# A change to a kernel

A Trainium2 kernel in raw Bass. Each change is traced through the code before it is run; then its result is given, and at the end why.

## The inputs

From the reference program:

~~~python
D_MODEL = 2048
BATCH = 1
SEQ = 512
DEPTH = 1
DEC_BATCH = 8
DEC_SEQ = 4
PAST_LEN = 4096
PAGE_SIZE = 128
D_MIX = D_MODEL
D_GLA = D_MIX // 2
GLA_HEADS = 4
GLA_DK = D_GLA // 2 // GLA_HEADS
GLA_DV = D_GLA // GLA_HEADS
GLA_RANK = 16
GLA_TAU = 16.0
GLA_CHUNK = 64
D_CONV = D_MIX // 4
CONV_W = 3
D_CM = D_MIX // 4
CM_HEADS = 4
CM_HD = D_CM // CM_HEADS
CM_CHUNK = 128
D_FF = ((8 * D_MODEL + 3 * 256 - 1) // (3 * 256)) * 256
EPS = 1e-6
IN_SIZES = (GLA_HEADS * GLA_DK, GLA_HEADS * GLA_DK, D_GLA, D_GLA, GLA_RANK,
            D_CONV, D_CONV, D_CONV, D_CM, D_CM)
D_IN = sum(IN_SIZES)
kernel_name = "hybrid_gla_shortconv_chunkmlp_step"
_drawn_inputs = setup_inputs
def setup_inputs(seed: int = 0) -> dict:
    key = jax.random.key(seed)
    ks = jax.random.split(key, 24)
    nrm = lambda k, s: jax.random.normal(k, s, dtype=jnp.float32)
    return {
        "x_prompt": nrm(ks[0], (BATCH, SEQ, D_MODEL)),
        "x_sample": nrm(ks[1], (DEC_BATCH, DEC_SEQ, D_MODEL)),
        "state_gla": nrm(ks[2], (DEPTH, DEC_BATCH, GLA_HEADS, GLA_DK, GLA_DV)),
        "state_conv": nrm(ks[3], (DEPTH, DEC_BATCH, CONV_W - 1, D_CONV)),
        "norm1_g": 1.0 + 0.05 * nrm(ks[4], (DEPTH, D_MODEL)),
        "w_in": nrm(ks[5], (DEPTH, D_MODEL, D_IN)) * D_MODEL ** -0.5,
        "w_a2": nrm(ks[6], (DEPTH, GLA_RANK, GLA_HEADS * GLA_DK)) * GLA_RANK ** -0.5,
        "b_a": 0.1 * nrm(ks[7], (DEPTH, GLA_HEADS * GLA_DK)),
        "gla_g": 1.0 + 0.05 * nrm(ks[8], (DEPTH, D_GLA)),
        "conv_w": nrm(ks[9], (DEPTH, CONV_W, D_CONV)) * CONV_W ** -0.5,
        "conv_b": 0.01 * nrm(ks[10], (DEPTH, D_CONV)),
        "cm_ln_g": 1.0 + 0.05 * nrm(ks[11], (DEPTH, D_CM)),
        "cm_ln_b": 0.01 * nrm(ks[12], (DEPTH, D_CM)),
        "cm_ws": 0.1 * nrm(ks[13], (DEPTH, CM_HEADS, CM_CHUNK, CM_CHUNK)),
        "cm_bs": 1.0 + 0.1 * nrm(ks[14], (DEPTH, CM_HEADS, CM_CHUNK)),
        "w_out": nrm(ks[15], (DEPTH, D_MIX, D_MODEL)) * D_MIX ** -0.5,
        "norm2_g": 1.0 + 0.05 * nrm(ks[16], (DEPTH, D_MODEL)),
        "w_gate": nrm(ks[17], (DEPTH, D_MODEL, D_FF)) * D_MODEL ** -0.5,
        "w_up": nrm(ks[18], (DEPTH, D_MODEL, D_FF)) * D_MODEL ** -0.5,
        "w_down": nrm(ks[19], (DEPTH, D_FF, D_MODEL)) * D_FF ** -0.5,
        "final_g": 1.0 + 0.05 * nrm(ks[20], (D_MODEL,)),
    }
def setup_inputs(seed=0):
    import zlib
    import numpy as np
    out = dict(_drawn_inputs(seed))
    spreads = {}
    factors = {'gla_g': 3.239, 'conv_b': 8.0, 'cm_ln_b': 5.759, 'cm_bs': 3.194, 'norm2_g': 2.826}
    for name, (base, spread) in spreads.items():
        noise = np.random.default_rng([zlib.crc32(name.encode()), seed]).standard_normal(out[name].shape)
        drawn = base * np.exp(spread * noise) if base else spread * noise
        out[name] = __import__('jax').numpy.asarray(drawn.astype(out[name].dtype))
    for name, factor in factors.items():
        out[name] = (out[name] * factor).astype(out[name].dtype)
    return out
~~~

## The kernel

This version passes the check below. Parts that the changes do not touch are left out, as marked.

~~~python
import math
from contextlib import ExitStack
import concourse.bass as bass
from concourse import mybir
F32 = mybir.dt.float32
F32R = mybir.dt.float32r
I32 = mybir.dt.int32
ALU = mybir.AluOpType
ACT = mybir.ActivationFunctionType
P = 128
D = 2048
KT = D // P
TP = 512
DB, DS = 8, 4
TS = DB * DS
T = TP + TS
QB = P + DS
TH = T // 2
HEADS, DK, DV, RANK = 4, 128, 256, 16
CHUNK = 64
KZ = 6 * RANK + 2
NCHUNK = TP // CHUNK
PAIRS = NCHUNK // 2
DFF = 5632
FT = DFF // P
EPS = 1e-6
T_Q, T_CV, T_CONV, T_CU, T_R, N_IN = 1, 17, 21, 33, 37, 39
HK = KT // 2
CH = HK * P
RING = 4
SHIFT = 4
BACKWARD = (2, 5)
RAW = 2
NP = 7
NR = 3
NQ = NR + 6
HQ = 6
Q_ORDER = (0, 1, 2, 3, 4, None, 5, 6)
NPQ = len(Q_ORDER)
C_Q = 10
C_T = C_Q + NPQ * NQ
C_OUT = C_T + 2 * (N_IN - T_CV)
MIX_SINGLE_AT = C_OUT - 6
HP = HK // 2
PAIRS_H = (3, 3, 4, 4, 4, 4)
PAIR_AT = tuple(sum(PAIRS_H[:c]) for c in range(len(PAIRS_H)))
NCH = len(PAIRS_H)
BATCHES = KT // 4
C_B = C_OUT + NP * BATCHES
C_ST = C_B + KT
NS = FT + NCH * BATCHES
HID_FORM = (0, 3, 6, 1, 4, 2, 5)
TAIL = NS - BATCHES
C11, C22, C12, C21 = range(4)
PARTS = ((0, 1), (1, 1), (0, 0), (1, 0))
HELD = TAIL - 1
HELD_ORDER = (0, 1, 2, 5, 4)
LAST_ORDER = HELD_ORDER + (3, 3, 6, 6)
T_OF = (0, 3, 1, 2)
T_LAST = HK - 1
MIX_ORDER = list(range(4, 12)) + list(range(12, KT)) + list(range(4))
HEAD_ORDER = (2, 3, 1, 0)
# ... lines 63 to 73 stand in the diff
ON_AT = tuple(C_T + i for i in (31, 32.5, 34, 35.5))
R_AT = C_T + 36
Z_BANK = (0, 1, 2, 3, 3)
WARM = 14
NV_OUT = 10
SPLIT_AT = {1: 2, 7: 3, 11: 4, 15: 5}
V_G1, V_G2, V_GF, V_GLA, V_CW, V_CB, V_LG, V_LB, NV = 0, 16, 32, 48, 56, 68, 72, 76, 80
A_KINDS = ("var1", "vt", "z", "b", "mu", "var_cm", "vvt", "p", "s", "on")
V_KINDS = A_KINDS + ("kdt", "zc", "qs")
def has_part(kinds, piece):
    return piece[0] in kinds and (kinds is V_KINDS or piece[0] != "s" or piece[1] == 1)
def mixer_plan():
    plan = {}
    for kind, places in (("var1", (VAR1_AT,)), ("z", Z_AT), ("b", B_AT), ("kdt", (KDT_AT,)), ("qs", QS_AT),
                         ("mu", (MU_AT,)), ("var_cm", (VAR_CM_AT,)), ("vvt", (VVT_AT,)), ("zc", ZC_AT), ("vt", VT_AT),
                         ("p", P_AT), ("s", S_AT), ("on", ON_AT)):
        for i, c in enumerate(places):
            plan.setdefault(c, []).append((kind, i))
    order = [piece for c in sorted(plan) for piece in plan[c]]
    return plan, order
def tile_of(c):
    return c // 2 if c < C_Q else T_CV + (c - C_T) // 2
class Count:
    def __init__(self):
        self.n = 0
    def up(self):
        self.n += 1
        return self.n
def build(nc, xT, w_alr, w_in, w_kv, w_kc, w_oa, w_out, w_gu, w_d4, w_d3, vecs, wa2, wm, wsbd, bs, s0, cbuf, ident, tri, maskA, maskS,
          bmask, yT, gla_p, gla_s, conv_o, cmv):
    with ExitStack() as ctx:
        def sb(name, shape, dt=F32):
            return ctx.enter_context(nc.sbuf_tensor(name, shape, dt))
        def sem(name):
            return ctx.enter_context(nc.semaphore(name))
        vec = sb("vec", [P, NV])
        idn = sb("idn", [P, P])
        onesf = sb("onesf", [P, P])
        rstd = sb("rstd", [P, T])
        tmp = sb("tmp", [P, 2, T])
        one = sb("one", [1, 1])
        cst = sb("cst", [P, 4, 2 + 2 * DB])
        w_raw = sb("w_raw", [P, RAW, CH])
        w_hi = sb("w_hi", [P, RING, CH + SHIFT], F32R)[:, :, 0:CH]
        w_lo = sb("w_lo", [P, RING, CH + SHIFT], F32R)[:, :, 0:CH]
        with nc.sbuf_tensor("y_first", [P, 4, HK, TH], F32) as y_first:
            pass
        op_hi = sb("op_hi", [P, KT, T], F32R)
        op_lo = sb("op_lo", [P, KT, T], F32R)
        with ExitStack() as late:
            late.enter_context(nc.sbuf_tensor("trunk_head", [P, 9, T], F32))
            hf_hi = late.enter_context(nc.sbuf_tensor("hf_hi", [P, NP, TH], F32R))
            hf_lo = late.enter_context(nc.sbuf_tensor("hf_lo", [P, NP, TH], F32R))
        trunk = sb("trunk", [P, KT, T])
        with nc.sbuf_tensor("y_second", [P, 4, HK, TH], F32) as y_second:
            pass
        with ExitStack() as late:
            sg_hi = late.enter_context(nc.sbuf_tensor("sg_hi", [P, 3, HK, TH], F32R))
            sg_lo = late.enter_context(nc.sbuf_tensor("sg_lo", [P, 3, HK, TH], F32R))
            hst = late.enter_context(nc.sbuf_tensor("hst", [P, 4, T], F32))
            w_22 = late.enter_context(nc.sbuf_tensor("w_22", [P, CH], F32))
            w_12 = late.enter_context(nc.sbuf_tensor("w_12", [P, CH], F32))
            w_s = late.enter_context(nc.sbuf_tensor("w_s", [P, CH], F32))
        with ExitStack() as late:
            th = late.enter_context(nc.sbuf_tensor("th", [P, 4, HQ, TH], F32R))
            tl = late.enter_context(nc.sbuf_tensor("tl", [P, 4, HQ, TH], F32R))
            alr_b = late.enter_context(nc.sbuf_tensor("alr_b", [P, T], F32))
            kv_22 = late.enter_context(nc.sbuf_tensor("kv_22", [P, HQ * P], F32))
            kv_12 = late.enter_context(nc.sbuf_tensor("kv_12", [P, HQ * P], F32))
            kv_s = late.enter_context(nc.sbuf_tensor("kv_s", [P, HQ * P], F32))
            kv_c = late.enter_context(nc.sbuf_tensor("kv_c", [P, CH], F32))
        with ExitStack() as states:
            s0_hi = states.enter_context(nc.sbuf_tensor("s0_hi", [P, 2, 4 * DV], F32R))
            s0_lo = states.enter_context(nc.sbuf_tensor("s0_lo", [P, 2, 4 * DV], F32R))
        with ExitStack() as late:
            late.enter_context(nc.sbuf_tensor("mix_head", [P, KT, T], F32))
            fa_hi = late.enter_context(nc.sbuf_tensor("fa_hi", [P, 3, HP, TH], F32R))
            fa_lo = late.enter_context(nc.sbuf_tensor("fa_lo", [P, 3, HP, TH], F32R))
        mix = sb("mix", [P, KT, T])
        kd = sb("kd", [P, 4, HEADS * DK])
# ... lines 154 to 254 left out
        post_v = sem("post_v")
# ... lines 256 to 350 left out
        def parts(kinds, piece):
            return sum(has_part(kinds, p) for p in order[:number(piece)])
# ... lines 353 to 411 left out
        def _(sp):
# ... lines 413 to 451 left out
            def store_s0(i):
                sp.wait_ge(post_v, parts(V_KINDS, ("s", i + 2)))
                sp.dma_start(s0_dram(gla_s, i), S0[:, i % 2, :]).then_inc(s0_out[i % 2], 16)
            def load_s0(i, again=0):
# ... lines 456 to 459 left out
                else:
                    sp.wait_ge(chunk_done, C_T)
# ... lines 462 to 496 left out
            for c in range(C_T, C_OUT):
                if c == C_T + 6:
                    sp.wait_ge(chunk_done, C_T)
                    sp.dma_start(wa2s, wa2).then_inc(wa_in, 16)
                if c == C_T + 14:
# ... lines 502 to 504 left out
                if c == C_T + 15:
# ... lines 506 to 513 left out
                if c == P_AT[-1] + 10:
                    sp.wait_ge(post_v, parts(V_KINDS, ("p", PAIRS - 1)))
# ... lines 516 to 526 left out
                if c == C_T:
                    sp.wait_ge(lo_ready, split_q(NPQ * (NQ - 1) + 4))
                    sp.dma_start(w_raw[:, 0, :], w_in[2 * 4]).then_inc(w_landed[0], 16)
                elif c == C_T + 1:
                    sp.wait_ge(s_kv_made, 4 * NQ - 1)
                    sp.dma_start(w_raw[:, 1, :], w_in[2 * 4 + 1]).then_inc(w_landed[1], 16)
                else:
                    load(c, w_in[c - C_T + 2 * 4], c)
# ... lines 535 to 673 left out
            nc.gpsimd.affine_select(out=wsb[:], in_=wsb[:], compare_op=ALU.is_ge, fill=0.0, base=0,
                                    pattern=[[0, 4], [1, TS]], channel_multiplier=-1).then_inc(zeroed, 1)
            for i, a in enumerate((1, 0)):
                pool.wait_ge(factor, i + 1)
                pool.wait_ge(y_scaled, KT + 4 * i)
                for k in range(NV_OUT, KT, 2):
                    y = trunk[:, k:k + 2, a * TH:(a + 1) * TH]
                    nc.gpsimd.tensor_tensor(y_out[a][k // HP][:, k % HP:k % HP + 2, :], y, rstd[:, a * TH:(a + 1) * TH].unsqueeze(1).to_broadcast([P, 2, TH]),
                                            ALU.mult).then_inc(out_p, 1)
        @block.scalar
        def _(act):
            own, took = Count(), Count()
            def chain(ins):
                ins.then_inc(a_own, 1)
                act.wait_ge(a_own, own.up())
            def load_tables(function):
                chain(nc.scalar.activation(one[:], one[:], function))
            def load_log():
                nc.scalar.preload_act_table_set("natural_log_exp_and_others")
            def take():
                act.wait_ge(v_to_a, took.up())
            def split_hi(c, slot):
                act.wait_ge(w_landed[slot % RAW], landed(c, slot))
                if not isinstance(c, int) or c >= 6:
                    act.wait_ge(chunk_done, c - 3)
                nc.scalar.copy(w_hi[:, slot % RING, :], w_raw[:, slot % RAW, :]).then_inc(hi_ready, 1)
            act.dma_start(vec[:], vecs).then_inc(consts_in, 16)
            act.dma_start(w_raw[:, 0, 0:CH // 2], w_in[0][:, 0:CH // 2]).then_inc(first_in, 16)
            act.wait_ge(zeroed, 1)
            load_tables(ACT.Sqrt)
            act.wait_ge(consts_in, 16)
            for k in range(KT):
                if k in (0, 2):
                    act.wait_ge(x_single[k // 2], 16)
                else:
                    act.wait_ge(x_in[k // 2], 16)
                nc.scalar.mul(op_hi[:, k, :], trunk[:, k, :], vec[:, V_G1 + k:V_G1 + k + 1]).then_inc(op_h, 1)
                if k == 0:
                    act.wait_ge(first_in, 16)
                    nc.scalar.copy(w_hi[:, 2, 0:CH // 2], w_raw[:, 0, 0:CH // 2]).then_inc(first_hi, 1)
                elif k == 1:
                    act.wait_ge(alr_w_in, 16)
                    act.wait_ge(zeroed, 3)
                    nc.scalar.copy(alw[:, :, 0:RANK], al_raw.rearrange("p (k m) -> p k m", k=KT)).then_inc(alr_hi, 1)
                    act.wait_ge(w_landed[0], landed(2, 2))
                    nc.scalar.copy(w_hi[:, 2, CH // 2:], w_raw[:, 0, CH // 2:]).then_inc(hi_ready, 1)
                elif k in SPLIT_AT:
                    split_hi(SPLIT_AT[k], SPLIT_AT[k])
            def early(out, src):
                nc.scalar.copy(two(out), src).then_inc(acc_free, 1)
            def t_hi_kv(i):
                at, end = GROUPS[i]
                act.wait_ge(kvt_made, 3 * (i + 1))
                nc.scalar.copy(th[:, :, at:end, :], xg[:, at:end, :, :].rearrange("p i b t -> p b i t")).then_inc(kvt_h, 1)
            act.wait_ge(alr_w, 1)
            for k in range(KT):
                if k >= 2:
                    act.wait_ge(sq_add, k - 1)
                nc.scalar.activation(tmp[:, k % 2, :], trunk[:, k, :], ACT.Square).then_inc(sq_done, 1)
                if k < 2 * HQ:
                    act.wait_ge(op_rdy, k + 1)
                    nc.scalar.mul(trunk[:, k, :], trunk[:, k, :], vec[:, V_G1 + k:V_G1 + k + 1]).then_inc(x_scaled, 1)
                if k == HK:
                    split_hi(6, 6)
                    act.wait_ge(chunk_done, 4)
                    early(alr, g23[0:2 * RANK, :, 0:TH])
                    early(q_first, accv(1))
                if k in (9, 12):
                    split_hi(4 + k // 3, 4 + k // 3)
                if k == 13:
                    act.wait_ge(chunk_done, 6)
                    act.wait_ge(kvt_rdy, 1)
                    early(qT[:, 1, :], accv(2))
                if k in (7, 11):
                    t_hi_kv(k // 4 - 1)
            def split_s0_hi(i):
                act.wait_ge(s0_in[i % 2], 16 * (i // 2 + 1))
                if i >= 2:
                    act.wait_ge(inter, number(("qs", i - 2)))
                if i == 0:
# ... lines 754 to 759 stand in the diff
                for e in range(2):
                    nc.scalar.activation(osq[:, e, :], mix[:, 2 * HEAD_ORDER[h] + e, :], ACT.Square).then_inc(osq_a, 1)
            def post(kind, i):
                if kind in ("z", "var_cm", "on"):
                    load_log()
                act.wait_ge(inter, number((kind, i)))
                last = None
                if kind == "var1":
                    last = nc.scalar.activation(two(rstd[:]), g01[:, :, 0:TH], ACT.Sqrt, bias=EPS, scale=1.0 / D)
                elif kind == "vt":
                    if i:
                        last = nc.scalar.copy(v[:, 4 * i - 2:4 * i, :, :], g23[:].rearrange("p a (j e) -> p a j e", j=4))
                elif kind == "z":
                    js = range(4) if i == 0 else (4,)
                    rows = P if i == 0 else TS
                    for j in js:
                        last = nc.scalar.activation(loga[0:rows, j, :], g[Z_BANK[j]][0:rows, :], ACT.Abs)
                    chain(last)
                    for j in js:
                        last = nc.scalar.activation(loga[0:rows, j, :], loga[0:rows, j, :], ACT.Exp, scale=-1.0)
                    chain(last)
                    for j in js:
                        last = nc.scalar.activation(loga[0:rows, j, :], loga[0:rows, j, :], ACT.Ln, bias=1.0)
                        if j < 3:
                            last.then_inc(a_to_v, 1)
                elif kind == "b":
                    w = 4 * (P if i < 4 else TS)
                    nc.scalar.activation(ex_p[:, 0:w], g[0][:, 0:w], ACT.Exp).then_inc(a_to_v, 1)
                    nc.scalar.activation(ex_n[:, 0:w], g[0][:, 0:w], ACT.Exp, scale=-1.0).then_inc(a_to_v, 1)
                    take()
                    last = nc.scalar.activation(ex_g[:, 0:w], ex_g[:, 0:w], ACT.Exp)
                elif kind == "mu":
                    for h in range(4):
                        take()
                        if h >= 2:
                            act.wait_ge(cm_add, h - 1)
                        last = nc.scalar.activation(cmq[:, h % 2, :], mix[:, 12 + h, :], ACT.Square)
                        if h < 3:
                            last.then_inc(cm_sq, 1)
                elif kind == "var_cm":
                    chain(nc.scalar.activation(two(lnb[:]), g23[:, :, 0:TH], ACT.Ln, bias=EPS, scale=1.0 / (4 * P)))
                    last = nc.scalar.activation(lnb[:], lnb[:], ACT.Exp, scale=-0.5)
                elif kind == "vvt":
                    act.wait_ge(post_v, parts(V_KINDS, ("var_cm", 0)))
                    act.dma_start(cmv, mix[:, 12:16, TP:T]).then_inc(cmv_out, 16)
                    nc.scalar.copy(vvt[:, 2, :], g[2])
                    last = nc.scalar.copy(vvt[:, 3, :], g[3])
                elif kind == "p":
                    last = nc.scalar.copy(mix[:, 0:8, P * i:P * (i + 1)],
                                          g01[:].rearrange("p a (s t) -> p (a s) t", s=4))
                elif kind == "s":
                    if i == 1:
                        nc.scalar.copy(vs4[0:TS, :], vs)
                        nc.scalar.copy(vs4[2 * TS:3 * TS, :], vs).then_inc(a_to_v, 1)
                        last = nc.scalar.copy(mix[:, 0:8, TP:T], g[0][:, 0:8 * TS].rearrange("p (s t) -> p s t", s=8))
                elif kind == "on":
                    chain(nc.scalar.activation(two(orstd), g01[:, :, 0:TH], ACT.Ln, bias=EPS, scale=1.0 / DV))
                    last = nc.scalar.activation(orstd, orstd, ACT.Exp, scale=-0.5)
                if last is None:
                    last = act.nop()
                last.then_inc(post_a, 1)
                if kind == "on" and i < 3:
                    out_squares(i + 1)
            def evac(t):
                if T_CV <= t < T_CONV:
                    take()
                    m = mix[:, 12 + t - T_CV, :]
                    nc.scalar.activation(m, m, ACT.Gelu).then_inc(gelu_done, 1)
                elif t >= T_CU:
                    gate_tile(t - T_CU, ACT.Gelu if t < T_R else ACT.Silu)
            def op_hi_tile(k):
                if k < KT - 2:
                    act.wait_ge(mix_done, k - 3)
                act.wait_ge(chunk_done, C_OUT)
                nc.scalar.copy(op_hi[:, k, :], mix[:, MIX_ORDER[k], :]).then_inc(op_h, 1)
            def mix_single_hi():
                act.wait_ge(mix_done, 4)
                act.wait_ge(front_done, 2 * NR)
                act.wait_ge(post_v, parts(V_KINDS, order[-1]))
                act.wait_ge(inter, number(order[-1]))
# ... lines 840 to 923 left out
            for i in range(4):
# ... lines 925 to 927 left out
                split_hi(C_T + i, C_T + i)
            for c in range(C_T, C_OUT):
# ... lines 930 to 947 left out
                if c == OSQ_AT:
                    act.wait_ge(post_v, parts(V_KINDS, ("p", PAIRS - 1)))
                    act.wait_ge(post_a, parts(A_KINDS, ("p", PAIRS - 1)))
                    out_squares(0)
                split_hi(c + 4, c + 4)
                if c == R_AT:
                    act.wait_ge(r_in, 16)
                    for i in range(2 * NR):
                        nc.scalar.activation(trunk[:, KT - 2 * NR + i, :], trunk[:, KT - 2 * NR + i, :], ACT.Silu)\
# ... lines 957 to 1028 left out
            def silu_gate(q):
                act.wait_ge(gate_in, q + 1)
                nc.scalar.activation(gate, gate, ACT.Silu).then_inc(gate_act, 1)
# ... lines 1032 to 1080 left out
            load_tables(ACT.Sqrt)
# ... lines 1082 to 1129 left out
            for s in range(1, NS - 1):
                for idx in range(NP if s != HELD else len(HELD_ORDER)):
# ... lines 1132 to 1138 left out
                    if s <= FT:
                        if idx == 0 and s >= 3 and s % 2:
                            hidden_t_hi(s - 2)
                        if s == 1 and idx == 1:
                            std()
                            load_tables(ACT.Silu)
# ... lines 1145 to 1194 left out
        def _(pe):
# ... lines 1196 to 1259 left out
            def piece(kind, i):
# ... lines 1261 to 1270 left out
                elif kind == "var_cm":
                    before = order[:number(("mu", 0))]
                elif (kind, i) == ("s", 0):
                    before = order[:number(("var_cm", 0))]
                if (kind, i) == ("zc", 0):
                    pe.wait_ge(post_v, parts(V_KINDS, ("vvt", 0)))
                elif any(p[0] in V_KINDS for p in before):
                    pe.wait_ge(post_v, sum(p[0] in V_KINDS for p in before))
# ... lines 1279 to 1301 left out
                elif kind == "mu":
                    pe.wait_ge(cm_sum, 3)
                    last = ones_product(g23, lnb[:])
                elif kind == "var_cm":
# ... lines 1306 to 1432 left out
            for c in range(C_T, C_OUT):
# ... lines 1434 to 1607 left out
        def _(dve):
# ... lines 1609 to 1722 left out
            def post(kind, i):
                dve.wait_ge(inter, number((kind, i)))
                last = None
                if kind == "var1":
                    dve.wait_ge(post_a, parts(A_KINDS, (kind, i)))
# ... lines 1728 to 1730 left out
                elif kind == "z":
                    for j in (range(4) if i == 0 else (4,)):
# ... lines 1733 to 1735 left out
                        else:
                            dve.wait_ge(post_a, parts(A_KINDS, (kind, i)))
# ... lines 1738 to 1740 left out
                elif kind == "b":
# ... lines 1742 to 1761 left out
                    dve.wait_ge(post_a, parts(A_KINDS, (kind, i)))
# ... lines 1763 to 1770 left out
                        nc.vector.tensor_tensor(heads(ex_g), kT[:, :, tok], heads(ex_g), ALU.mult)
                    last = nc.vector.tensor_tensor(kT[:, :, tok], kT[:, :, tok], heads(ex_n), ALU.mult)
                elif kind == "kdt":
                    chain(kd_out(4))
                    last = nc.vector.tensor_tensor(egp[:, ::2, :], egp[:, ::2, :], egp[:, 1::2, :], ALU.mult)
                elif kind == "mu":
                    for h in range(4):
                        nc.vector.scalar_tensor_tensor(out=two(mix[:, 12 + h, :]), in0=g23[:, :, 0:TH],
                                                       scalar=-1.0 / (4 * P), in1=two(mix[:, 12 + h, :]),
                                                       op0=ALU.mult, op1=ALU.add).then_inc(v_to_a, 1)
                    for h in range(4):
                        if h < 3:
                            dve.wait_ge(cm_sq, h + 1)
                        else:
                            dve.wait_ge(post_a, parts(A_KINDS, (kind, i)))
                        if h == 0:
                            last = nc.vector.tensor_copy(lnb[:], cmq[:, 0, :])
                        else:
                            dve.wait_ge(cm_add, h)
                            last = nc.vector.tensor_tensor(lnb[:], lnb[:], cmq[:, h % 2, :], ALU.add)
                        if h < 3:
                            last.then_inc(cm_add, 1)
                elif kind == "var_cm":
                    dve.wait_ge(post_a, parts(A_KINDS, (kind, i)))
                    for h in range(4):
                        last = nc.vector.scalar_tensor_tensor(out=mix[:, 12 + h, :], in0=mix[:, 12 + h, :],
                                                              scalar=vec[:, V_LG + h:V_LG + h + 1], in1=lnb[:],
                                                              op0=ALU.mult, op1=ALU.mult)
                    chain(last)
                    for h in range(4):
                        last = nc.vector.tensor_scalar(mix[:, 12 + h, :], mix[:, 12 + h, :],
                                                       vec[:, V_LB + h:V_LB + h + 1], None, ALU.add)
                elif kind == "vvt":
                    nc.vector.tensor_copy(vvt[:, 0, :], g[0])
                    last = nc.vector.tensor_copy(vvt[:, 1, :], g[1])
                elif kind == "zc":
                    if i == 0:
                        nc.vector.tensor_copy(vvts[:], g[0][0:TS, :])
                    hs = range(3) if i == 0 else (3,)
                    for h in hs:
                        last = nc.vector.tensor_tensor(
                            mix[:, 12 + h, 0:TP].rearrange("p (j t) -> p j t", j=4),
                            g[(h + 1) % 4].rearrange("p (j t) -> p j t", j=4),
                            bsb[:, h * P:(h + 1) * P].unsqueeze(1).to_broadcast([P, 4, P]), ALU.add)
                    if i == 1:
                        dve.wait_ge(cmv_out, 16)
                        for h in range(4):
                            last = nc.vector.tensor_tensor(
                                mix[:, 12 + h, TP:T].rearrange("p (b t) -> p b t", b=DB),
                                g[1][:, h * TS:(h + 1) * TS].rearrange("p (b t) -> p b t", b=DB),
                                bsb[:, h * P:h * P + DS].unsqueeze(1).to_broadcast([P, DB, DS]), ALU.add)
                elif kind == "vt":
                    if i == 1:
                        nc.vector.tensor_copy(alr_r[2 * RANK:4 * RANK, :], alr)
                        chain(nc.vector.tensor_copy(alr_r[0:2 * RANK, :], alr))
                        nc.vector.memset(f32(alr_r[6 * RANK:KZ, :]), -1.0)
                        nc.vector.tensor_tensor(alr_r[4 * RANK:6 * RANK, :], alr, f32(alr_r[0:2 * RANK, :]),
                                                ALU.subtract)
                    if i == 2:
                        dve.wait_ge(wa_in, 16)
                        dve.wait_ge(mid_in, 16 * 7)
                        chain(nc.vector.tensor_copy(wa2r, wa2s))
                        nc.vector.tensor_tensor(wa2r[2 * RANK:4 * RANK, :], wa2s[2 * RANK:4 * RANK, :],
                                                f32(wa2r[2 * RANK:4 * RANK, :]), ALU.subtract)
                        rows = slice(6 * RANK, KZ)
                        nc.vector.scalar_tensor_tensor(out=wa2r[rows, :], in0=f32(wa2r[rows, :]),
                                                       scalar=idn[rows, KZ - 1:KZ], in1=wa2s[rows, :],
                                                       op0=ALU.mult, op1=ALU.subtract)
                    if i == 0:
                        last = nc.vector.tensor_copy(vs.rearrange("t (a e) -> t a e", a=2), g01[0:TS])
                    else:
                        last = nc.vector.tensor_copy(v[:, 4 * i - 4:4 * i - 2, :, :],
                                                     g01[:].rearrange("p a (j e) -> p a j e", j=4))
                elif kind == "p":
                    for h in range(HEADS):
                        ds = g[2 + h // 2][:, (h % 2) * DV:(h % 2 + 1) * DV]
                        if i == 0:
                            last = nc.vector.tensor_copy(S[:, h, :], ds)
                        else:
                            last = nc.vector.scalar_tensor_tensor(out=S[:, h, :], in0=S[:, h, :],
                                                                  scalar=egp[:, 2 * i, h:h + 1], in1=ds,
                                                                  op0=ALU.mult, op1=ALU.add)
                elif kind == "qs":
                    if i % 2 and i < 7:
                        last = query_blocks(i // 2 + 1)
                    if i == 7:
                        last = nc.vector.tensor_copy(o_tok.rearrange("t (a e) -> t a e", a=2), g01[0:2 * TS])
                elif kind == "s":
                    if i == 0:
                        for r in (0, TS):
                            nc.vector.tensor_copy(ovm[r:r + TS, :].rearrange("s (h t) -> s h t", h=HEADS),
                                                  idn[r:r + TS, r:r + TS].unsqueeze(1).to_broadcast([TS, HEADS, TS]))
                        chain(nc.vector.memset(ATs, 0.0))
                        last = nc.vector.copy_predicated(ATs, mS[2 * TS:], g[2][2 * TS:3 * TS, 0:HEADS * TS])
                    elif i == 1:
                        take()
                        for q in (1, 3):
                            nc.vector.tensor_tensor(vs4[q * TS:(q + 1) * TS, :], vs, f32(vs4[2 * TS:3 * TS, :]),
                                                    ALU.subtract)
                        last = mask_kd(0)
                    else:
                        n = i - 2
                        h, half = n // 2, n % 2
                        dve.wait_ge(s0_in[n % 2], 16 * (4 + n // 2 + 1))
                        if n + 1 < 8:
                            mask_kd(n + 1)
                        for b in range(4):
                            last = nc.vector.scalar_tensor_tensor(
                                out=S0[:, n % 2, b * DV:(b + 1) * DV], in0=S0[:, n % 2, b * DV:(b + 1) * DV],
                                scalar=egs[:, h, 4 * half + b:4 * half + b + 1],
                                in1=g[2 + b // 2][:, (b % 2) * DV:(b % 2 + 1) * DV], op0=ALU.mult, op1=ALU.add)
                elif kind == "on":
                    dve.wait_ge(post_a, parts(A_KINDS, (kind, i)))
                    if i < 3:
                        out_square_sum(i + 1)
                    for e in range(2):
                        m = 2 * HEAD_ORDER[i] + e
                        last = nc.vector.scalar_tensor_tensor(out=mix[:, m, :], in0=mix[:, m, :],
                                                              scalar=vec[:, V_GLA + m:V_GLA + m + 1], in1=orstd,
                                                              op0=ALU.mult, op1=ALU.mult)
                if last is None:
                    last = dve.nop()
                last.then_inc(post_v, 1)
            zpp = zp[:, 0:2 + TP]
            zps = zp[:, 2 + TP:].rearrange("p (b t) -> p b t", b=DB)
            def conv_tile(i):
                nc.vector.tensor_tensor(zpp[:, 2:], tmp[:, 0, 0:TP], tmp[:, 1, 0:TP], ALU.mult)
                nc.vector.tensor_tensor(zps[:, :, 2:], tmp[:, 0, TP:T].rearrange("p (b t) -> p b t", b=DB),
                                        tmp[:, 1, TP:T].rearrange("p (b t) -> p b t", b=DB), ALU.mult)
                chain(nc.vector.tensor_copy(zps[:, :, 0:2], cbs[:, i, :].rearrange("p (b t) -> p b t", b=DB)))
                mp = mix[:, 8 + i, 0:TP]
                ms = mix[:, 8 + i, TP:T].rearrange("p (b t) -> p b t", b=DB)
                for z, m, n in ((zpp, mp, TP), (zps, ms, DS)):
                    def tap(j):
                        return z[:, j:j + n] if n == TP else z[:, :, j:j + n]
                    for j in range(3):
                        w = vec[:, V_CW + 4 * j + i:V_CW + 4 * j + i + 1]
                        if j == 0:
                            chain(nc.vector.tensor_scalar(m, tap(0), w, vec[:, V_CB + i:V_CB + i + 1],
                                                          ALU.mult, ALU.add))
                        else:
                            chain(nc.vector.scalar_tensor_tensor(out=m, in0=tap(j), scalar=w, in1=m,
                                                                 op0=ALU.mult, op1=ALU.add))
                nc.vector.tensor_copy(cst[:, i, 0:2], zpp[:, TP:TP + 2])
                nc.vector.tensor_copy(cst[:, i, 2:].rearrange("p (b t) -> p b t", b=DB), zps[:, :, DS:DS + 2])
            def cm_total(j):
                dve.wait_ge(gelu_done, j)
                if j > 2:
                    dve.wait_ge(cm_sum, j - 2)
                nc.vector.tensor_tensor(lnb[:], mix[:, 12, :] if j == 2 else lnb[:], mix[:, 11 + j, :], ALU.add)\
                    .then_inc(cm_sum, 1)
            def gated(i):
                m = mix[:, 12 + i if i < 4 else i - 4, :]
                dve.wait_ge(silu_r, i + 1)
                nc.vector.tensor_tensor(m, m, tmp[:, i % 2, :], ALU.mult).then_inc(mix_done, 1)
            def evac(t):
                if t < T_CONV:
                    j = t - T_CV
                    normalised(two(mix[:, 12 + j, :]), acc[t % 2])
                    dve.wait_ge(acc_free, t + 1)
                    dve.nop().then_inc(v_to_a, 1)
                    if j >= 2:
                        cm_total(j)
                elif t < T_CU:
                    i, part = divmod(t - T_CONV, 3)
                    if part == 0 and i >= 1:
# ... lines 1937 to 1947 left out
                else:
                    i = t - T_CU
# ... lines 1950 to 2097 left out
            split_lo(C_T, C_T)
# ... lines 2099 to 2104 left out
            split_lo(C_T + 1, C_T + 1)
            kv_outputs(NQ - 1, C12)
            split_lo(C_T + 2, C_T + 2)
            kv_outputs(NQ - 1, C21)
            split_lo(C_T + 3, C_T + 3)
            nc.vector.tensor_tensor(qT[:, 0, :], q_first, rstd[:], ALU.mult)
            nc.vector.tensor_tensor(qT[:, 1:4, :], qT[:, 1:4, :], rstd[:].unsqueeze(1).to_broadcast([P, 3, T]), ALU.mult)
            for c in range(C_T, C_OUT):
                for kind, i in plan.get(c - 0.5, ()):
                    if kind in V_KINDS:
# ... lines 2115 to 2132 left out
                for kind, i in plan.get(c, ()):
                    if kind in V_KINDS:
# ... lines 2135 to 2138 left out
                if c == R_AT + 1:
                    dve.wait_ge(post_v, parts(V_KINDS, ("on", 2)))
# ... lines 2141 to 2525 left out
def kernel(**inputs):
# ... lines 2527 to 2537 left out
    parts, at = [], 0
    for n in (HEADS * DK, HEADS * DK, HEADS * DV, HEADS * DV, RANK, 512, 512, 512, 512, 512):
        parts.append(w[:, at:at + n])
        at += n
    wq, wk, wv, wr, wal, wcb, wcc, wch, wcu, wcv = parts
# ... lines 2543 to 2605 left out
~~~

## The check

Each version is built for the chip and then run in the instruction-level simulator with its race detector on. The run must end, and the outputs must be finite and agree with the reference within bounds. A version can fail by a data race, a semaphore race, a deadlock, NaN or inf, wrong values, a read of memory that it has not written, or a refusal by the build. The simulator fills memory that was never written with NaN and refuses most reads of bytes that still belong to an earlier tile. The race detector takes semaphore waits and drains, with what follows from them, as order. Queue order serves between TensorE's matmuls and transposes, except in the row-tile case below; on another engine it does not order a compute instruction's write after an earlier compute instruction's read, whatever the distance. It also counts as data races, when nothing orders them, two engines on one PSUM bank and 32-partition quadrant, reads included; two matmuls from different row tiles of one tiling mode into one bank and quadrant; and two Pool instructions in which different Q7 cores both read or both write the same 16 partitions, the cores being counted from each operand's start partition. A wait on an engine's compute instruction covers its earlier compute instructions. Most reads of SBUF or PSUM bytes last written under another tensor's name are refused, padding included.

## Change 1, to the kernel above

~~~diff
--- before.py
+++ after.py
@@ -63,11 +63,11 @@
 GROUPS = ((0, 2), (2, 4), (4, 6))
 VAR1_AT = 8
 VT_AT = tuple(C_T + i for i in range(3))
-Z_AT = (C_T + 3, C_T + 7)
-B_AT = tuple(C_T + i for i in (5, 6.5, 8, 9.5, 11))
-KDT_AT = C_T + 12.5
+Z_AT = (C_T + 3, C_T + 6)
+B_AT = tuple(C_T + i for i in (5, 7, 8.5, 10, 11.5))
+KDT_AT = C_T + 13
 QS_AT = tuple(C_T + 14 + i for i in range(8))
-MU_AT, VAR_CM_AT, VVT_AT, ZC_AT = C_T + 16.5, C_T + 18.5, C_T + 23, (C_T + 24, C_T + 25)
+MU_AT, VAR_CM_AT, VVT_AT, ZC_AT = C_T + 17.5, C_T + 19.5, C_T + 23, (C_T + 24, C_T + 25)
 S_AT = (C_T + 20, C_T + 22) + tuple(C_T + i for i in (26.5, 27.5, 28.5, 29.5, 30.5, 32, 33, 34.5))
 P_AT = tuple(C_T + 26 + i for i in range(4))
 OSQ_AT = C_T + 29
@@ -754,6 +754,8 @@
                     act.wait_ge(inter, number(("kdt", 0)))
                 nc.scalar.copy(s0_hi[:, i % 2, :], S0[:, i % 2, :]).then_inc(s0_split_h, 1)
             def gate_tile(i, function):
+                if i == T_R - T_CU:
+                    load_tables(ACT.Silu)
                 take()
                 nc.scalar.activation(tmp[:, i % 2, :], tmp[:, i % 2, :], function).then_inc(silu_r, 1)
             def out_squares(h):
~~~

### Trace

1. The hunks in order.
 - `Z_AT` second place: C_T+7 to C_T+6. It touches g[3] (`Z_BANK[4]`) and loga[0:TS, 4].
 - `B_AT`: (5, 6.5, 8, 9.5, 11) to (5, 7, 8.5, 10, 11.5). It touches g[0], ex_p, ex_n, ex_g, qT and kT.
 - `KDT_AT`: 12.5 to 13. `MU_AT`: 16.5 to 17.5. `VAR_CM_AT`: 18.5 to 19.5. The last two touch g23, lnb and mix[12:16].
 - `gate_tile`: `load_tables(ACT.Silu)` before `take()` at i == 4. It writes `one` and raises a_own by one.

2. Order of pieces, from `mixer_plan`. Old offsets: vt 0,1,2; z0 3; b0 5; b1 6.5; z1 7; b2 8; b3 9.5; b4 11; kdt 12.5; qs0 14, qs1 15, qs2 16, mu 16.5, qs3 17, qs4 18, var_cm 18.5, qs5 19, qs6 and s0 20, qs7 21. New: z0 3; b0 5; z1 6; b1 7; b2 8.5; b3 10; b4 11.5; kdt 13; qs0 to qs3 14..17; mu 17.5; qs4 18; qs5 19; var_cm 19.5; qs6, s0 20. Two swaps result: z1 moves before b1, and mu and var_cm each move one qs later. All counts come from `order`, through `number` and `parts`, so they follow.

3. Half places. The vector loop reads `plan.get(c - 0.5, ())` and `plan.get(c, ())`. Every new place is a multiple of 0.5 from the integer C_T, and 8.5, 11.5, 17.5, 19.5 have the form of the old 6.5 and 9.5. No piece is orphaned. The dictionary keys C_T + 7 and 7.0 compare equal, so key type does not matter.

4. z1 before b1: can bank g[0] or g[3] collide? z1 reads `g[Z_BANK[j]]`, j = 4, bank 3, rows 0:32. z0 used banks 0 to 3, and z1 reuses bank 3 after z0. b0 stood between them before and still does (5 < 6). b1 lies in g[0], another bank. Piece `b` index 4 takes the samples, `w = 4 * (P if i < 4 else TS)`, and needs loga row 4 from z1; z1 at 6 precedes 11.5. That order holds.

5. a_to_v and v_to_a counts. z1 on Activation has j = 4, so `if j < 3` adds no a_to_v. The b pieces give two a_to_v each and one `take()`. The vector side takes in the same `order`, so the swap keeps the streams matched. The TensorE waits `sum(p[0] in V_KINDS for p in before)`; for z and b the `before` lines are left out.

6. mu and TensorE. `mu` covers the ones product into g23, read by `two(mix...)` on vector. Banks 2 and 3 are read by mu's post and rewritten by `var_cm`, whose `before = order[:number(("mu", 0))]` follows. For `s0`, `before = order[:number(("var_cm", 0))]`; s0 writes g[2]. var_cm at 19.5 precedes 20, so this still holds all earlier pieces' reads. Between mu and var_cm now stand qs4 and qs5; formerly qs3 and qs4. Do qs pieces use g23? Vector's `qs` reads only `g01[0:2 * TS]` at i = 7; its accumulation in g01 leaves g23 alone on the printed lines.

7. mu's inputs. `pe.wait_ge(cm_sum, 3)` needs cm_total up to j = 4 and the GELU of T_CV tiles, chunks C_T to C_T+7. A later mu is safer there. Is lnb or mix[12:16] wanted by another before 19.5? `gated` for i < 4 touches mix[12+i] at tiles T_R (offset 32), after zc at 24. vvt at 23 follows var_cm. The consumer `cmv` store waits on `parts(V_KINDS, ("var_cm", 0))`.

8. query_blocks. `if i % 2 and i < 7` runs at qs1, qs3, qs5 on vector; mu formerly preceded qs3 and now follows it. query_blocks and mu share no printed buffer. S0 slot splits wait on `number(("qs", i - 2))`, recomputed.

9. tmp and conv. Conv tiles occupy offsets 8 to 31; `conv_tile` writes mix[8+i] and zp. The mixer pieces touch loga, ex_*, kT. A shift of half a place moves emission relative to these, with no shared printed buffer. Could the later b or kdt deadlock? kdt at 13 precedes qs0 at 14, and `("kdt", 0)` guards split_s0_hi(0). The line placing that split is left out. If Activation meets it at 13 or earlier, its wait on `inter` is for TensorE's kdt. TensorE's kdt needs vector b4 and Activation b4, at 11.5, while the split's place is unseen; a split issued after b4's post closes it.

10. var_cm placement against the ring. At c = 20 vector runs `plan.get(19.5)` first, and Activation's loop is assumed matching. TensorE's piece at 19.5 waits for mu's posts from 17.5; between them are two chunks, as before. SP's only V_KINDS waits in this range are `store_s0` and the `("p", 3)` one, both later.

11. load_tables at i = T_R - T_CU = 4. `chain` raises a_own and waits `own.up()`, so the counter agrees. `one` is [1,1], was initialised before the first `load_tables`, and Silu of a finite value stays finite. T_R tiles then run with `ACT.Silu`. At R_AT (C_T+36) Silu follows over trunk. Tile 4 completes at about chunk C_T+33 and the on pieces at 34 and 35.5 call `load_log()`. Does a missing set then give wrong Silu? The Trainium skill's ScalarE page says a back-end pass places a load before every activation that needs one; `load_tables` is only an early activation. It sits before `take()`, whose increment does not depend on it. Repeated Sqrt and Silu of `one` could not reach NaN: only functions of `load_tables` rewrite it, and Sqrt follows later. Silu of a positive value is positive, so the later Sqrt is defined; Silu of zero is zero.

12. Forecast. Counts follow `order`, the swaps keep banks apart, and the table load is chained. The riskiest access is the g23 write by var_cm and s0 after the shifted mu, closed by `before = order[:number(("mu", 0))]` and its var_cm counterpart. The remaining risk lies in left-out `before` lines for b, z and qs. The version is expected to pass.

Verdict before the run: it passes the check (chance of passing: 77 in 100).

### Result

The version failed with a semaphore race.

~~~text
SemaphoreRace: PE (I-8169) waits for semaphore $130 post_v >= 17, which can be met by DVE (I-17242) (incremented it to 17) and also by DVE (I-17245) (incremented it to 18): on hardware the wait may pass after either.
~~~

## Trying a fix

PE's `var_cm` waits for `order[:number(("mu", 0))]`. Counted from `mixer_plan`, with `var1` first, `mu` is piece 17 and `qs4` is 18. DVE increments to 17 on mu's last vector instruction. Its `post` for `qs4` sets no `last`, so a bare `dve.nop()` raises 18, held only by `inter`, which PE raises before it reaches `var_cm`. The 18 follows neither the wait nor mu's increment. `MU_AT` set this off: formerly `qs3`, with its `query_blocks`, came next. `VAR_CM_AT` makes the same slip: `s0` waits for 20, while the `qs6` nop raises 21. A repair must order every nop's increment after the earlier ones; doing that in `post` covers both and keeps the new places.

~~~diff
--- before.py
+++ after.py
@@ -1892,4 +1892,5 @@
                                                               op0=ALU.mult, op1=ALU.mult)
                 if last is None:
+                    dve.wait_ge(post_v, parts(V_KINDS, (kind, i)) - 1)
                     last = dve.nop()
                 last.then_inc(post_v, 1)
~~~

Every piece counts in `V_KINDS`, so the new wait asks for exactly the posts issued before: 17 at `qs4`, 20 at `qs6`. DVE alone raises `post_v` on the printed lines, and all those posts precede the wait, so it cannot deadlock. The nop and everything behind it then follow the increments that PE counted. The risk left is a second fault in the left-out waits of `z`, `b` or `qs`, whose order also changed. Chance of passing: 85 in 100.

The patched version passed the check.

The pass confirms that holding the nops in `post` satisfies the check at `qs4` and `qs6`; the patched version was not run on a chip. It cures the fault and keeps every line of the change. "A repair must order every nop's increment" asks too much: the printed waits need it only at `qs4` and `qs6`. At `qs4` and `qs6` the new wait gives up DVE's running ahead.

## Why change 1 failed

The rule: for a wait for at least a count, an increment beyond it is safe when it is ordered after the wait, or after the increments that the wait counted. `inter` gives the nop neither.

Before the change no nop stood directly behind a piece whose count TensorE's `var_cm` or `s0` waits for: mu was followed by qs3, and var_cm by qs5, both with `query_blocks` work.

A chip could be harmed. The Trainium skill's PSUM page says that a sequencer nop can increment while earlier engine work is in flight, so TensorE could pass its wait for var_cm while mu's last add into `lnb` is unfinished. TensorE's own `var_cm` lines are left out; if they read `lnb`, as its `mu` line does, they would read it too early.

The trace in hindsight. Step 8 looked only for a shared buffer: "query_blocks and mu share no printed buffer". It saw that mu now follows qs3 but never asked what qs4 posts. Step 2's "All counts come from `order`" and step 10's "waits for mu's posts" are right about the number, but a right number does not show that only mu's increment can meet it. The printed `if i % 2 and i < 7`, `last = dve.nop()` and `before = order[:number(("mu", 0))]` showed the hazard, with the PSUM page on trailing nops. Step 12 calls the access after mu "closed by `before = order[:number(("mu", 0))]`", and step 6 says that the wait of `s0` "still holds all earlier pieces' reads". Both overlook that each wait can pass on the nop's increment. Step 12 placed the remaining risk in the left-out `before` lines, while the fault lay in printed ones.

Step 11 misplaces the new table load: tile `T_R` is 37, so its chunks are C_T+40 and C_T+41, not about C_T+33, and it comes after the `on` pieces and after the Silu at `R_AT`, which the step says follows it. Step 7 calls offset 32 `T_R`; it is `T_CU` (33), since `gated` with i < 4 serves those tiles. Neither slip bears on this failure.

To carry over. When pieces that share a counting semaphore are reordered, check for each waited value which later increments could also meet it, a bare nop's above all, and whether each of them is ordered after the wait or after the increments that the wait counts.
